# Transformer layers with mixed attention branches, dense and expert feed-forward blocks

A Trainium2 kernel in Tile, and a series of changes to it. Each change is traced through the code, then its result is given.

The kernel streams weight blocks through `Stream`, which loads each block and splits it into a rounded F32R part and a remainder; `mm3` then forms a product from three matmuls that accumulate in one PSUM bank. Bank tiles come from two pools through `pa` and `pb`, and ScalarE and VectorE move results to SBUF, with `evac_split` making the next F32R pair. Attention heads and decayed scores are traced a step at a time between the matmuls of other units: `later` and `beside` queue the steps, `tick` issues them, and `finished` drains the queues. `joined` traces the end of one block and the start of the next under a manual schedule for ScalarE and VectorE. Semaphores are generated from the tile accesses, and tiles of one tag share `bufs` slots.

## The kernel

This version passes the check below. Parts that the changes do not touch are left out, as marked.

~~~python
import math
from contextlib import ExitStack
import numpy as np
import concourse.bass as bass
import concourse.tile as tile
from concourse import mybir
from concourse._compat import with_exitstack
F32 = mybir.dt.float32
F32R = mybir.dt.float32r
BF16 = mybir.dt.bfloat16
U32 = mybir.dt.uint32
I32 = mybir.dt.int32
AF = mybir.ActivationFunctionType
ALU = mybir.AluOpType
AX = mybir.AxisListType
PSUM = bass.MemoryType.PSUM
D = 1024
S = 256
KD = D // 128
DFF = 2816
NE = 8
DFE = 3584
NCH = DFE // 512
NEG = -1e30
RAW, HI, LO, LAG = 2, 4, 4, 2
PRIO, PIECES, PM = 400, 2, 2
QK, ROPE, AVD, AVH = 1, 0, 1, 2
LAM_INIT = 0.8 - 0.6 * math.exp(-0.3 * 1)
ALPHA = 4.0 ** 0.25
MS = {mybir.EngineType.Activation, mybir.EngineType.DVE}
LOGEXP = "natural_log_exp_and_others"
C_ID, C_ONES, C_MISC, C_KEEP = 0, 128, 256, 288
C_F1, C_COSM, C_SINM, C_CAUS, C_F1E = 288, 288, 304, 320, 448
C_HM, C_HME = 448, 768
C_DA, C_COSD, C_SIND, C_DAE = 768, 768, 832, 896
C_RT, C_STRI, C_IOTA, C_N = 896, 896, 1024, 1152
P_QM, P_KM, P_QF, P_KF, P_QC, P_KC, P_HN, P_DN, P_BF, P_LAM, P_LB, P_RG, P_N = 0, 1, 2, 3, 4, 5, 6, 7, 8, 9, 13, 37, 69
def constants():
    c = np.zeros((128, C_N), np.float32)
    p = np.arange(128)
    pos = np.arange(S, dtype=np.float32)
    c[p, C_ID + p] = 1.0
    c[:, C_ONES:C_ONES + 128] = 1.0
    inv_m = (1.0 / (np.float32(500000.0) ** (np.arange(8, dtype=np.float32) * np.float32(2.0) / np.float32(16)))).astype(np.float32)
    inv_d = (np.float32(10000.0) ** (-np.arange(32, dtype=np.float32) / np.float32(32))).astype(np.float32)
    ang_m = (pos[None, :] * inv_m[:, None]).astype(np.float32)
    ang_d = (pos[None, :] * inv_d[:, None]).astype(np.float32)
    for t in range(2):
        tk = slice(t * 128, t * 128 + 128)
        c[:, C_COSM + 8 * t:C_COSM + 8 * t + 8] = np.cos(ang_m[:, tk]).T
        c[:, C_SINM + 8 * t:C_SINM + 8 * t + 8] = np.sin(ang_m[:, tk]).T
        c[:, C_COSD + 32 * t:C_COSD + 32 * t + 32] = np.cos(ang_d[:, tk]).T
        c[:, C_SIND + 32 * t:C_SIND + 32 * t + 32] = np.sin(ang_d[:, tk]).T
    c[:, C_STRI:C_STRI + 128] = (p[:, None] < p[None, :])
    c[:, C_IOTA:C_IOTA + 128] = p[None, :]
    c[:, C_CAUS:C_CAUS + 128] = np.where(p[None, :] <= p[:, None], 0.0, NEG)
    for i, b in enumerate((32, 16, 8, 4, 2)):
        t = p[p % b >= b // 2]
        c[:, C_HM + 64 * i:C_HM + 64 * (i + 1)] = (p[:, None] // b == t[None, :] // b) & (p[:, None] % b < b // 2)
    m = C_MISC
    c[8:16, m] = 1.0
    c[0:8, m + 1] = -1.0
    for h in range(8):
        c[h, m + 2 + h] = 1.0
        c[8 + h, m + 10 + h] = 1.0
    c[:, m + 18] = p % 64 < 16
    c[:, m + 19] = p % 64 >= 16
    c[:, m + 20:m + 28] = np.arange(8)[None, :]
    return c
def params(i):
    t = np.zeros((128, P_N), np.float32)
    for col, name in ((P_QM, "g_q_moba"), (P_KM, "g_k_moba"), (P_QF, "g_q_fox"), (P_KF, "g_k_fox")):
        t[0:64, col] = i[name][0]
        t[64:128, col] = i[name][0]
    t[:, P_QC] = i["g_q_mem"][0]
    t[:, P_KC] = i["g_k_mem"][0]
    t[:, P_HN] = i["hg_norm_g_2"]
    t[:, P_DN] = i["da_norm_g_2"]
    t[0:8, P_BF] = i["b_forget"][0]
    t[8:16, P_BF] = i["b_forget"][0]
    t[0:64, P_LAM:P_LAM + 4] = i["da_lam_2"].T
    t[:, P_LB:P_LB + 24] = i["hg_lb_2"].reshape(3, 8, 128).transpose(2, 0, 1).reshape(128, 24)
    t[:, P_RG:P_RG + 16] = i["g_q_moba"][0][0:16]
# ... lines 84 to 87 left out
    def cols8(w, c0, n):
        out.extend((w, None, 0, 8, c, 256) for c in range(c0, c0 + n, 256))
    def cols4(w, c0, n, rows=D):
        out.extend((w, None, k, 4, c, 512) for c in range(c0, c0 + n, 512) for k in range(0, rows, 512))
    def rows2(w, r0=0, n=D):
        out.extend((w, None, k, 2, 0, D) for k in range(r0, r0 + n, 256))
    def ffn(g, u, d):
        for f in range(0, DFF, 256):
            cols8(g, f, 256)
            cols8(u, f, 256)
            if f:
                rows2(d, f - 256, 256)
        rows2(d, DFF - 256, 256)
# ... lines 101 to 135 left out
class Stream:
# ... lines 137 to 143 left out
    def drop(self, pool):
        r = self.rings["r"]
        i = self.turn["r"] % len(r)
        self.rings["r"], self.turn["r"] = [p for p in r[i:] + r[:i] if p is not pool], 0
    def seek(self, i):
        self.n_load = self.n_split = self.n_use = i
    def grow(self, kind, more):
        self.turn[kind] = len(self.rings[kind])
        self.rings[kind] = self.rings[kind] + list(more)
    def _tile(self, kind, dtype):
# ... lines 154 to 156 left out
        return p.tile([128, 2048], dtype, tag="w" + kind, name="w" + kind, bufs=ring.count(p))
# ... lines 158 to 174 left out
    def ahead(self, n):
        while self.n_split < min(len(self.kinds), self.n_use + n):
            self._split()
    def get(self, ahead=None):
        self.ahead(len(self.rings["h"]) if ahead is None else ahead + 1)
        k = self.kinds[self.n_use][3]
        h, l = self.parts.pop(self.n_use)
        self.n_use += 1
        return (h.rearrange("p (k c) -> p k c", k=k), l.rearrange("p (k c) -> p k c", k=k))
@with_exitstack
def tile_kernel(ctx: ExitStack, tc: tile.TileContext, cst, par, wst, x, mem, g_mix, g_mem, g_ffn, w_forget,
                moe_w_router, ln_g, ln_b, out):
    nc = tc.nc
    V, A, T = nc.vector, nc.scalar, nc.tensor
    kinds, first_expert = plan()
    pool = lambda name, bufs=1, **k: ctx.enter_context(tc.tile_pool(name=name, bufs=bufs, **k))
    const = pool("const")
    wp = pool("wp")
    W = Stream(nc, wst, kinds, [wp] * RAW, [wp] * HI, [wp] * LO)
# ... lines 194 to 198 left out
    def pa(name="pa"):
        return psA.tile([128, 512], F32, tag="A", name=name)
    def pb(name="pb"):
        return psB.tile([128, 512], F32, tag="B", name=name)
    def half(ps):
        return ps.rearrange("p (b t) -> p b t", b=2)
    c1 = ctx.enter_context(ExitStack())
    f1 = c1.enter_context(tc.tile_pool(name="f1", bufs=1))
    cs = const.tile([128, C_KEEP], F32, name="cs")
    pr = const.tile([128, P_N], F32, name="pr")
    res = const.tile([128, 2, D], F32, name="res")
    identb = const.tile([128, 128], BF16, name="identb")
    causb = const.tile([128, 128], BF16, name="causb")
    cf = f1.tile([128, C_F1E - C_F1], F32, name="cf")
    memt = f1.tile([128, 2, D], F32, tag="mg", name="memt")
    wf = f1.tile([128, KD, 8], F32, name="wf")
    def bcast(sp, row):
        t = sp.tile([128, D], F32, tag="gb", name="gb", bufs=2)
        nc.sync.dma_start(out=t, in_=row.partition_broadcast(128))
        return t
    def bcast2(t, l, j):
        for c, row in enumerate((ln_g, ln_b)):
            nc.sync.dma_start(out=t[:, c * D:c * D + D], in_=row[l, j].partition_broadcast(128))
        return t[:, 0:D], t[:, D:2 * D]
    A.preload_act_table_set(LOGEXP)
    warm = f1.tile([128, 128], BF16, name="warm")
# ... lines 225 to 237 left out
    def logexp_after(ins):
        with tc.issue_after(ins.ins):
            A.preload_act_table_set(LOGEXP)
    def rstd_begin(ms, scale, eps):
        v, r = (sm.tile([128, 1], F32, tag=n, name=n, bufs=4) for n in ("nv", "nr"))
# ... lines 243 to 246 left out
    def rstd_end(v, r):
        w = sm.tile([128, 1], F32, tag="nw", name="nw", bufs=4)
# ... lines 249 to 252 left out
    def inv_sqrt(m, eps, between):
        v, r, w = (mo.tile([128, 2], F32, name=n) for n in ("iv", "ir", "iw"))
        i = mo.tile([128, 2], I32, name="ii")
# ... lines 256 to 267 left out
    def urgent():
        return tc.high_priority(offset=PRIO)
    def evac_split(hi, lo, ps):
        A.activation(out=hi, in_=ps, func=AF.Copy)
        V.tensor_tensor(lo, ps, hi.bitcast(F32), op=ALU.subtract)
    def new_x():
        return (act.tile([128, KD, S], F32R, tag="xh", name="xh"), act.tile([128, KD, S], F32R, tag="xl", name="xl"))
    def to_fm(X, src, t, c, bank):
        ps = bank("tp").rearrange("p (k c) -> p k c", k=4)
        for k in range(4):
            T.transpose(ps[:, k], src[:, k * 128:k * 128 + 128], ident)
        r, tk = slice(4 * c, 4 * c + 4), slice(t * 128, t * 128 + 128)
        return lambda: evac_split(X[0][:, r, tk], X[1][:, r, tk], ps)
    def mm3(ps, pairs, first=True, last=True, late=1, mid=None):
        n = len(pairs)
        for i, ((ah, al), (bh, bl)) in enumerate(pairs):
            T.matmul(ps, ah, bh, start=first and i == 0, stop=False)
            if late:
                T.matmul(ps, al, bh, start=False, stop=False)
            else:
                T.matmul(ps, ah, bl, start=False, stop=False)
        if mid is not None:
            mid()
        for i, ((ah, al), (bh, bl)) in enumerate(pairs):
            if late:
                T.matmul(ps, ah, bl, start=False, stop=last and i == n - 1)
            else:
                T.matmul(ps, al, bh, start=False, stop=last and i == n - 1)
    def rms_t(X, src, gb, t, bank, n2):
        st = sm.tile([128, 1], F32, tag="rst", name="rst")
# ... lines 298 to 304 left out
        def turned():
            for c in range(2):
                to_fm(X, n[:, c * 512:c * 512 + 512], t, c, bank)()
        return turned
    beside, soon, ready = [], [], []
    def later(fn, ticks, holds=True):
        soon.append([ticks, fn, holds])
    def tick():
        for s in soon:
            s[0] -= 1
        while soon and soon[0][0] < 0:
            soon.pop(0)[1]()
        while beside and not any(s[2] for s in soon):
            if callable(beside[0]):
                beside.pop(0)()
                return
            if next(beside[0], "end") != "end":
                return
            beside.pop(0)
    def finished():
        while soon or beside:
            tick()
        ready.clear()
    def fm_unit(X, nk=8, cols=256):
        wh, wl = W.get()
        outs = []
        for c2 in range(0, cols, 256):
            ps = half(pa("fm"))
            for b in range(2):
                c = slice(c2 + b * 128, c2 + b * 128 + 128)
                mm3(ps[:, b], [((wh[:, k, c], wl[:, k, c]), (X[0][:, k], X[1][:, k])) for k in range(nk)],
                    late=0)
                if nk == 8 or b:
                    tick()
            outs.append(ps)
        return outs
    def tok_cols(X, ahead=None):
        w = [W.get(ahead), W.get(ahead)]
        for t in range(2):
            tk = slice(t * 128, t * 128 + 128)
            ps = pa("tk")
            mm3(ps, [((X[0][:, k, tk], X[1][:, k, tk]), (w[k // 4][0][:, k % 4], w[k // 4][1][:, k % 4]))
                     for k in range(KD)], mid=tick)
            tick()
            yield t, ps
    def rows_acc(y, w, accs, t, first, last, cols=(0, 1)):
        tk = slice(t * 128, t * 128 + 128)
        for c in cols:
            cc = slice(c * 512, c * 512 + 512)
            mm3(accs[2 * t + c], [((y[0][:, k, tk], y[1][:, k, tk]), (w[0][:, k, cc], w[1][:, k, cc]))
                                  for k in range(2)], first, last)
    def blocks2(Y, u):
        return Y[0][:, 2 * u:2 * u + 2], Y[1][:, 2 * u:2 * u + 2]
    def out_proj(Y, accs, after=None):
        for u in range(2):
            w = W.get()
            while (soon or beside) and u not in ready:
                tick()
            for t in range(2):
                rows_acc(blocks2(Y, u), w, accs, t, u == 0, False)
                tick()
            if after is not None:
                after(u)
        w = [W.get(), W.get(2)]
        def tail(t):
            for c in range(2):
                for u in (2, 3):
                    rows_acc(blocks2(Y, u), w[u - 2], accs, t, False, u == 3, (c,))
        return tail
    def joined(tail, finish, start, between=None):
        with tc.manual_schedule(engines=MS):
            tail(0)
            finish(0)
            tail(1)
            if between is not None:
                between()
            rest0 = start(0)
            finish(1)
            W.ahead(1)
            rest1 = start(1)
            W.ahead(2)
            rest0()
            rest1()
    def ffn_begin(X, ff):
        U = (ff.tile([128, 2, S], F32R, tag="uh", name="uh"), ff.tile([128, 2, S], F32R, tag="ul", name="ul"))
        w = []
        def start(t):
            if t == 0:
                w.extend((W.get(0), W.get(0)))
            tk = slice(t * 128, t * 128 + 128)
            ps = half(pa("gu"))
            for i in range(2):
                mm3(ps[:, i], [((X[0][:, k, tk], X[1][:, k, tk]), (w[i][0][:, k], w[i][1][:, k]))
                               for k in range(KD)])
            def rest():
                sg = ff.tile([128, 2, S], F32, tag="sg", name="sg")
                A.activation(out=sg[:, 0], in_=ps[:, 0], func=AF.Silu)
                V.tensor_tensor(sg[:, 0], sg[:, 0], ps[:, 1], op=ALU.mult)
                tp = pb("tp").rearrange("p (k c) -> p k c", k=4)
                for k in range(2):
                    T.transpose(tp[:, k], sg[:, 0, k * 128:k * 128 + 128], ident)
                evac_split(U[0][:, :, tk], U[1][:, :, tk], tp[:, 0:2])
            return rest
        return start, U
    def ffn(X, U, accs, ff):
        prev = U
        for f in range(256, DFF, 256):
            U = (ff.tile([128, 2, S], F32R, tag="uh", name="uh"), ff.tile([128, 2, S], F32R, tag="ul", name="ul"))
            (pg,) = fm_unit(X)
            sg = ff.tile([128, 2, S], F32, tag="sg", name="sg")
            last_silu = A.activation(out=sg, in_=pg, func=AF.Silu)
            (pu,) = fm_unit(X)
            V.tensor_tensor(sg, sg, pu, op=ALU.mult)
            evac_split(U[0], U[1], sg)
            if f < DFF - 256:
                w = W.get()
                for t in range(2):
                    rows_acc(prev, w, accs, t, f == 256, False)
                prev = U
        logexp_after(last_silu)
        w = [W.get(), W.get(2)]
        def tail(t):
            for c in range(2):
                for y, wd, e in ((prev, w[0], False), (U, w[1], True)):
                    rows_acc(y, wd, accs, t, False, e, (c,))
        return tail
    Xm, X = new_x(), new_x()
    vc = f1.tile([128, 2, 512], F32, name="v", tag="v", bufs=2)
# ... lines 433 to 441 left out
    n2 = f1.tile([128, 2, D], F32, tag="th", name="nrm", bufs=1)
    tok = tok_cols(Xm)
    for t in range(2):
        rms_t(Xm, memt, gb_mem, t, pa, n2)()
        if t == 0:
            busy(24)
        A.activation(out=vc[:, t], in_=next(tok)[1], func=AF.Copy)
    V.tensor_copy(identb, ident)
    V.tensor_copy(causb, cf[:, C_CAUS - C_F1:C_CAUS - C_F1 + 128])
    gq = f1.tile([128, 6], F32, name="gq")
    V.tensor_copy(gq, pr[:, 0:6])
    for c in (P_QM, P_KM):
        V.tensor_scalar(out=gq[:, c:c + 1], in0=gq[:, c:c + 1], scalar1=plain, scalar2=rot, op0=ALU.mult, op1=ALU.add)
    for c, f in ((P_QM, 0.125), (P_QF, 0.125), (P_QC, 128.0 ** -0.5)):
        V.tensor_scalar(out=gq[:, c:c + 1], in0=gq[:, c:c + 1], scalar1=f, scalar2=None, op0=ALU.mult)
    rc = f1.tile([128, 2, 2, 2, 8], F32, name="rc")
    rs = f1.tile([128, 2, 2, 2, 8], F32, name="rs")
    for j in range(2):
        g = pr[:, P_RG + 16 * j:P_RG + 16 * j + 16].rearrange("p (e i) -> p e i", e=2)
        for t in range(2):
            co, si = (cf[:, c - C_F1 + 8 * t:c - C_F1 + 8 * t + 8] for c in (C_COSM, C_SINM))
            V.tensor_tensor(rc[:, j, t], g, co[:, None, :].to_broadcast([128, 2, 8]), op=ALU.mult)
            V.scalar_tensor_tensor(out=rs[:, j, t, 0], in0=g[:, 1], scalar=-1.0, in1=si, op0=ALU.mult, op1=ALU.mult)
            V.tensor_tensor(rs[:, j, t, 1], g[:, 0], si, op=ALU.mult)
    wfh = f1.tile([128, KD, 16], F32R, name="wfh")
    wfl = f1.tile([128, KD, 16], F32R, name="wfl")
    for j in range(2):
        evac_split(wfh[:, :, 8 * j:8 * j + 8], wfl[:, :, 8 * j:8 * j + 8], wf)
    def row_norms(ps, n, eps, tables=True):
        H = 512 // n
        vw = lambda a: a.rearrange("p (h d) -> p h d", h=H)
        sq = sm.tile([128, 512], F32, tag="sq", name="sq", bufs=2)
        with urgent():
            A.activation(out=sq, in_=ps, func=AF.Square)
            m, r, w = (sm.tile([128, 8], F32, tag=f"q{i}", name=f"q{i}", bufs=2)[:, 0:H] for i in range(3))
            V.tensor_reduce(out=m, in_=vw(sq), axis=AX.X, op=ALU.add)
            V.tensor_scalar(out=m, in0=m, scalar1=1.0 / n, scalar2=eps, op0=ALU.mult, op1=ALU.add)
            if tables:
                A.activation(out=r, in_=m, func=AF.Ln)
                A.activation(out=r, in_=r, func=AF.Exp, scale=-0.5)
            else:
                i = r.bitcast(I32)
                V.tensor_scalar(out=i, in0=m.bitcast(I32), scalar1=1, scalar2=None, op0=ALU.logical_shift_right)
                V.tensor_scalar(out=i, in0=i, scalar1=-1.0, scalar2=float(0x5f3759df), op0=ALU.mult, op1=ALU.add)
            for _ in range(1 if tables else 3):
                V.tensor_tensor(w, r, r, op=ALU.mult)
                V.scalar_tensor_tensor(out=w, in0=w, scalar=-0.5, in1=m, op0=ALU.mult, op1=ALU.mult)
                V.scalar_tensor_tensor(out=r, in0=w, scalar=1.5, in1=r, op0=ALU.add, op1=ALU.mult)
            V.tensor_tensor(vw(sq), vw(ps), r[:, :, None].to_broadcast([128, H, n]), op=ALU.mult)
        return sq
    def turned4(src):
        tp = pb("tp").rearrange("p (k c) -> p k c", k=4)
        for k in range(4):
            T.transpose(tp[:, k], src[:, k * 128:k * 128 + 128], ident)
        return tp
    def qk_norm(X, gcol, n, between=None):
        dst = f1.tile([128, 4, S], F32, name="qk", tag="qk", bufs=4)
        for t, ps in tok_cols(X):
            d = row_norms(ps, n, 1e-6)
            if gcol in (P_QM, P_KM):
                j = gcol - P_QM
                x = d.rearrange("p (h d) -> p h d", h=8)[:, :, 0:16].rearrange("p h (e i) -> p h e i", e=2)
                a, b = (f1.tile([128, 8, 2, 8], F32, tag=f"ro{i}", name=f"ro{i}", bufs=1) for i in range(2))
                V.tensor_tensor(a, x, rc[:, j, t][:, None].to_broadcast([128, 8, 2, 8]), op=ALU.mult)
                for e in range(2):
                    V.tensor_tensor(b[:, :, e], x[:, :, 1 - e], rs[:, j, t, e][:, None].to_broadcast([128, 8, 8]),
                                    op=ALU.mult)
                V.tensor_tensor(x, a, b, op=ALU.add)
            def rest(t=t, d=d):
                A.activation(out=dst[:, :, t * 128:t * 128 + 128], in_=turned4(d), func=AF.Copy,
                             scale=gq[:, gcol:gcol + 1])
            later(rest, QK)
            if between is not None:
                between(t)
        return dst
    def val(X):
        v = f1.tile([128, 2, 512], F32, name="v", tag="v", bufs=2)
        for t, ps in tok_cols(X):
            A.activation(out=v[:, t], in_=ps, func=AF.Copy)
        return v
    def scores(sp, q, k, causal, bias=None, bufs=3, bank=None):
        n0 = 128 if causal else S
        ps = (bank or pb)("sc")[:, 0:n0 + S]
        P = sp.tile([128, 512], F32, name="P", tag="P", bufs=bufs)[:, 0:n0 + S]
        nmx = sm.tile([128, 2], F32, tag="nmx", name="nmx", bufs=4)
        sums = sm.tile([128, 2], F32, tag="sums", name="sums", bufs=4)
# ... lines 528 to 540 left out
    def attention(Y, nh, dh, q, k, v, causal, bias=None):
        hb = 128 // dh
        n0 = 128 if causal else S
        halves = ((0, slice(0, n0)), (1, slice(n0, n0 + S)))
        P, pt, yp = {}, {}, None
        def begin(h):
            P[h], rs = scores(f1, q(h), k(h), causal, bias(h) if bias is not None else None, bufs=3, bank=pa)
            for t, c in halves:
                V.tensor_scalar(out=P[h][:, c], in0=P[h][:, c], scalar1=rs[:, t:t + 1], scalar2=None, op0=ALU.mult)
        def turn(h):
            p = P.pop(h)
            pT = pb("pT").rearrange("p (c t) -> p c t", c=4)
            T.transpose(pT[:, 0], p[:, 0:128], ident)
            T.transpose(pT[:, 1], p[:, n0:n0 + 128], ident)
            T.transpose(pT[:, 2], p[:, n0 + 128:n0 + 256], ident)
            if not causal:
                T.transpose(pT[:, 3], p[:, 128:256], ident)
            pt[h] = f1.tile([128, 4, 128], F32, tag="pt", name="pt", bufs=2)
            n = 3 if causal else 4
            A.activation(out=pt[h][:, 0:n], in_=pT[:, 0:n], func=AF.Copy)
        def weigh(h, yp):
            r = h % (2 * hb)
            o = yp[(h % hb) * dh:(h % hb) * dh + dh, r // hb]
            hv = slice(h * dh, h * dh + dh)
            p = pt.pop(h)
            T.matmul(o, v[:, 0, hv], p[:, 0:2], start=True, stop=False)
            T.matmul(o[:, 128:256], v[:, 1, hv], p[:, 2], start=False, stop=causal)
            if not causal:
                T.matmul(o[:, 0:128], v[:, 1, hv], p[:, 3], start=False, stop=True)
            if r == 2 * hb - 1:
                b2 = h // hb - 1
                evac_split(Y[0][:, b2:b2 + 2], Y[1][:, b2:b2 + 2], yp)
        def step(i):
            nonlocal yp
            h = i - LAG - 1
            if h >= 0:
                if h % (2 * hb) == 0:
                    yp = half(pb("yp"))
                weigh(h, yp)
            if 0 <= i - LAG < nh:
                turn(i - LAG)
            if i < nh:
                begin(i)
        beside.extend(lambda i=i: step(i) for i in range(nh + LAG + 1))
    def pair(t):
        return lambda h: t[64 * (h % 2):64 * (h % 2) + 64, h // 2]
    n2 = f1.tile([128, 2, D], F32, tag="th", name="nrm", bufs=1)
    turned = [rms_t(X, res, gb_mix, t, pa, n2) for t in range(2)]
    kc = qk_norm(Xm, P_KC, 128, lambda t: turned[t]())
    qc = qk_norm(X, P_QC, 128)
    yc = new_x()
    attention(yc, 4, 128, lambda h: qc[:, h], lambda h: kc[:, h], vc, False)
    qm = qk_norm(X, P_QM, 64)
    km = qk_norm(X, P_KM, 64)
    vm = val(X)
    finished()
    ym = f1.tile([128, 4, S], F32R, name="yh"), f1.tile([128, 4, S], F32R, name="yl")
    attention(ym, 8, 64, pair(qm), pair(km), vm, True)
    mg = f1.tile([128, KD, S], F32, name="mg", tag="mg")
    def branch(Y, first=False):
        th = f1.tile([128, KD, S], F32, name="th", tag="th", bufs=1)
        for u in range(4):
            (ps,) = fm_unit(X)
            A.activation(out=th[:, 2 * u:2 * u + 2], in_=ps, func=AF.Copy)
        logexp_after(A.activation(out=th, in_=th, func=AF.Sigmoid))
        for u in range(2):
            for j, ps in enumerate(fm_unit(Y, nk=4, cols=512)):
                sl = slice(4 * u + 2 * j, 4 * u + 2 * j + 2)
                if first:
                    V.tensor_tensor(mg[:, sl], th[:, sl], ps, op=ALU.mult)
                else:
                    V.tensor_tensor(th[:, sl], th[:, sl], ps, op=ALU.mult)
                    V.tensor_tensor(mg[:, sl], mg[:, sl], th[:, sl], op=ALU.add)
    branch(yc, True)
    qf = qk_norm(X, P_QF, 64)
    kf = qk_norm(X, P_KF, 64)
    fp = pb("fp")[0:16, 0:S]
    mm3(fp, [((wfh[:, k], wfl[:, k]), (X[0][:, k], X[1][:, k])) for k in range(KD)])
    fx = f1.tile([16, S], F32, name="fx")
    fa = f1.tile([16, S], F32, name="fa")
    cum = f1.tile([16, S], F32, name="cum")
    V.tensor_scalar(out=fx, in0=fp, scalar1=pr[0:16, P_BF:P_BF + 1], scalar2=None, op0=ALU.add)
    A.activation(out=fa, in_=fx, func=AF.Abs)
    A.activation(out=fa, in_=fa, func=AF.Exp, scale=-1.0)
    A.activation(out=fa, in_=fa, func=AF.Ln, bias=1.0)
    V.scalar_tensor_tensor(out=fx, in0=fx, scalar=0.0, in1=fa, op0=ALU.min, op1=ALU.subtract)
    V.tensor_tensor_scan(out=cum, data0=cs[0:16, C_ONES:C_ONES + 1].to_broadcast([16, S]), data1=fx, initial=0.0,
                         op0=ALU.mult, op1=ALU.add)
    def fox_bias(h):
        m = C_MISC
        fq = f1.tile([16, S], F32, name="fq", tag="fq", bufs=1)
        fk = f1.tile([16, S], F32, name="fk", tag="fk", bufs=1)
        V.tensor_scalar(out=fq, in0=cum, scalar1=cs[0:16, m:m + 1], scalar2=cs[0:16, m + 2 + h:m + 3 + h],
                        op0=ALU.mult, op1=ALU.add)
        V.tensor_scalar(out=fk, in0=cum, scalar1=cs[0:16, m + 1:m + 2], scalar2=cs[0:16, m + 10 + h:m + 11 + h],
                        op0=ALU.mult, op1=ALU.add)
        return fq, fk
    vf = val(X)
    finished()
    yf = new_x()
    attention(yf, 8, 64, pair(qf), pair(kf), vf, True, fox_bias)
    branch(ym)
    finished()
    branch(yf)
    Y = new_x()
    for u in range(4):
        y = blocks2(Y, u)
        evac_split(y[0], y[1], mg[:, 2 * u:2 * u + 2])
    c1.close()
    c2 = ctx.enter_context(ExitStack())
    ff = c2.enter_context(tc.tile_pool(name="f2", bufs=2, reuse_waits="tile"))
    gb_ffn = bcast(ff, g_ffn)
    n2 = ff.tile([128, 2, D], F32, name="nrm", bufs=1)
    accs = [pb("acc") for _ in range(4)]
    tail = out_proj(Y, accs)
    X = new_x()
    start, U = ffn_begin(X, ff)
    def add_res(accs, t, c):
        cc = slice(c * 512, c * 512 + 512)
        V.tensor_tensor(res[:, t, cc], accs[2 * t + c], res[:, t, cc], op=ALU.add)
        return res[:, t, cc]
    def finish(t):
        for c in range(2):
            add_res(accs, t, c)
        rms_t(X, res, gb_ffn, t, pa, n2)()
    joined(tail, finish, start)
    wr = mo.tile([128, KD, 8], F32, name="wrt")
    nc.sync.dma_start(out=wr, in_=moe_w_router)
    ct = mo.tile([128, C_N - C_RT], F32, name="ct")
    nc.sync.dma_start(out=ct, in_=cst[:, C_RT:C_N])
    stri = ct[:, C_STRI - C_RT:C_STRI - C_RT + 128]
    iota = ct[:, C_IOTA - C_RT:C_IOTA - C_RT + 128]
    iota8 = cs[:, C_MISC + 20:C_MISC + 28]
    R = mo.tile([128, KD, 16], F32R, name="wrh")
    evac_split(R[:, :, 0:8], R[:, :, 8:16], wr)
    acc2 = [pb("acc") for _ in range(4)]
    tail = ffn(X, U, acc2, ff)
    X2 = new_x()
    def finish(t):
        for c in range(2):
            to_fm(X2, add_res(acc2, t, c), t, c, pa)()
    def ln_t(X, accs, gb, bb, bank, t):
        st = sm.tile([128, 2, 6], F32, tag="bst", name="bst")
        mv = sm.tile([128, 2], F32, tag="bmv", name="bmv")
        cols = [slice(c * 512, c * 512 + 512) for c in range(2)]
        for c, cc in enumerate(cols):
            V.scalar_tensor_tensor(out=res[:, t, cc], in0=res[:, t, cc], scalar=ALPHA, in1=accs[2 * t + c],
                                   op0=ALU.mult, op1=ALU.add)
            V.bn_stats(out=st[:, c], in_=res[:, t, cc])
        V.bn_aggr(out=mv, in_=st)
        v, r = rstd_begin(mv[:, 1:2], 1.0, 1e-5)
        for cc in cols:
            V.scalar_tensor_tensor(out=res[:, t, cc], in0=res[:, t, cc], scalar=mv[:, 0:1], in1=gb[:, cc],
                                   op0=ALU.subtract, op1=ALU.mult)
        r = rstd_end(v, r)
        place = []
        for c, cc in enumerate(cols):
            V.scalar_tensor_tensor(out=res[:, t, cc], in0=res[:, t, cc], scalar=r, in1=bb[:, cc], op0=ALU.mult,
                                   op1=ALU.add)
            place.append(to_fm(X, res[:, t, cc], t, c, bank))
        for p in place:
            p()
    def val8(v, X, c, ahead=None):
        tok = tok_cols(X, ahead)
        def start(t):
            ps = next(tok)[1]
            return lambda: A.activation(out=v[:, t, c * 512:c * 512 + 512], in_=ps, func=AF.Copy)
        return start
    ch = ctx.enter_context(ExitStack())
    hp = q0 = start = None
    def open_hp():
        nonlocal hp, q0, start
        c2.close()
        hp = ch.enter_context(tc.tile_pool(name="hp", bufs=1, reuse_waits="tile"))
        q0 = hp.tile([128, 4, S], F32, name="hq", tag="hq", bufs=2)
        tok = tok_cols(X2, 0)
        def start(t):
            ps = next(tok)[1]
            def rest():
                g = sm.tile([128, 512], F32, name="qs", tag="sq", bufs=2)
                A.activation(out=g, in_=ps, func=AF.Sigmoid)
                V.tensor_tensor(g, g, ps, op=ALU.mult)
                later(lambda: A.activation(out=q0[:, :, t * 128:t * 128 + 128], in_=turned4(g), func=AF.Copy), 0)
            return rest
    joined(tail, finish, lambda t: start(t), open_hp)
    v = hp.tile([128, 2, D], F32, name="v8")
    X = X2
    hc = hp.tile([128, C_HME - C_HM], F32, name="hcs")
    nc.sync.dma_start(out=hc, in_=cst[:, C_HM:C_HME])
    lbr = pr[:, P_LB:P_LB + 24].rearrange("p (r h) -> p r h", r=3)
    le = hp.tile([128, 3, 8], F32, name="le")
    lb = hp.tile([128, 8], F32, name="lb")
    om = hp.tile([128, 8], F32, name="om")
    V.tensor_tensor(lb, lbr[:, 0], lbr[:, 1], op=ALU.max)
    V.tensor_tensor(lb, lb, lbr[:, 2], op=ALU.max)
    V.tensor_tensor(le, lbr, lb[:, None, :].to_broadcast([128, 3, 8]), op=ALU.subtract)
    A.activation(out=le, in_=le, func=AF.Exp)
    V.tensor_tensor(lb, le[:, 0], le[:, 1], op=ALU.add)
# ... lines 739 to 741 left out
    V.tensor_scalar(out=om, in0=lb, scalar1=-1.0, scalar2=1.0, op0=ALU.mult, op1=ALU.add)
    gh = pr[:, P_HN:P_HN + 1]
    def query_forget(hf, begun=None):
        k, F = (hp.tile([128, 4, S], F32, name=n, tag=n, bufs=2) for n in ("hk", "hf"))
        q = begun or hp.tile([128, 4, S], F32, name="hq", tag="hq", bufs=2)
# ... lines 747 to 759 left out
    def decayed_scores(sc, q, k, F):
        sq = hp.tile([128, 8, 128], F32, name="ssq", tag="ssq", bufs=2)
        cross = hp.tile([128, 4, 128], F32, name="scr", tag="scr", bufs=2)
        def product(ps, st, Q):
            for h in range(4):
                T.matmul(ps[:, h], k[:, h, st * 128:st * 128 + 128], Q[:, h], start=True, stop=True)
        for st in range(2):
            ps = pb("lv").rearrange("p (h t) -> p h t", h=4)
            product(ps, st, q[:, :, st * 128:st * 128 + 128])
            V.tensor_tensor(sq[:, 4 * st:4 * st + 4], ps, ident[:, None, :].to_broadcast([128, 4, 128]), op=ALU.mult)
        yield
        Q = hp.tile([128, 4, S], F32, name="hQ", tag="hQ", bufs=2)
        V.tensor_tensor(Q, q, F, op=ALU.mult)
        dec, b, i = F, 1, 4
        while 2 * b < S:
            ps = pb("lv").rearrange("p (h t) -> p h t", h=8)
            for st in range(2):
                product(ps[:, 4 * st:4 * st + 4], st,
                        Q[:, :, st * 128:st * 128 + 128].rearrange("p h (n e b) -> p h n e b", e=2, b=b)[:, :, :, 1])
            if 2 * b >= 64:
                for r in range(0, 128, 2 * b):
                    A.activation(out=sq[r:r + b, :, r + b:r + 2 * b], in_=ps[r:r + b, :, r // 2:r // 2 + b], func=AF.Copy)
            else:
                mk = hc[:, 64 * i:64 * i + 64].bitcast(U32).rearrange("p (n b) -> p n b", b=b)
                V.copy_predicated(out=sq.rearrange("p h (n e b) -> p h n e b", e=2, b=b)[:, :, :, 1],
                                  mask=mk[:, None].to_broadcast([128, 8, 64 // b, b]),
                                  data=ps.rearrange("p h (n b) -> p h n b", b=b))
            n = 4 * S // (2 * b)
            vw = lambda t: t.rearrange("p h (n e b) -> p (h n) e b", e=2, b=b)
            dv = dec.rearrange("p h (n e) -> p (h n) e", e=2)
            V.tensor_tensor(vw(Q)[:, :, 1], vw(Q)[:, :, 1], dv[:, :, 0:1].to_broadcast([128, n, b]), op=ALU.mult)
            V.tensor_tensor(vw(k)[:, :, 0], vw(k)[:, :, 0], dv[:, :, 1:2].to_broadcast([128, n, b]), op=ALU.mult)
            nd = hp.tile([128, 4, S // (2 * b)], F32, name="nd", tag=f"nd{b}", bufs=1)
            V.tensor_tensor(nd.rearrange("p h n -> p (h n)"), dv[:, :, 0], dv[:, :, 1], op=ALU.mult)
            dec, b, i = nd, 2 * b, i - 1
            yield
        ps = pb("lv").rearrange("p (h t) -> p h t", h=4)
        product(ps, 0, Q[:, :, 128:256])
        A.activation(out=cross, in_=ps, func=AF.Copy)
        sc.append((sq, cross))
    gate = hp.tile([128, KD, S], F32, name="gate")
    Y = new_x()
    sc = []
    def weighed(u):
        sq, cross = sc[u // 2]
        ps = pb("ov")
        op = ps.rearrange("p (b t d) -> p b t d", b=2, t=2)
        for b in range(2):
            h = 2 * u + b
            hv = slice(h * 128, h * 128 + 128)
            T.matmul(op[:, b, 0], sq[:, h % 4], v[:, 0, hv], start=True, stop=True)
            T.matmul(op[:, b, 1], cross[:, h % 4], v[:, 0, hv], start=True, stop=False)
            T.matmul(op[:, b, 1], sq[:, 4 + h % 4], v[:, 1, hv], start=False, stop=True)
        d = row_norms(ps, 128, 1e-5, False)
        def rest():
            y, g = blocks2(Y, u), gate[:, 2 * u:2 * u + 2]
            yp = turned4(d).rearrange("p (b t) c -> p b (t c)", b=2)
            V.scalar_tensor_tensor(out=g, in0=yp, scalar=gh, in1=g, op0=ALU.mult, op1=ALU.mult)
            evac_split(y[0], y[1], g)
            ready.append(u)
        later(rest, AVH, False)
    def value_half(c):
        start = val8(v, X, c)
        for t in range(2):
            start(t)()
    first = query_forget(0, q0)
    beside.extend((lambda: None, decayed_scores(sc, *first)))
    value_half(0)
    second = query_forget(1)
    beside.extend((lambda: None, decayed_scores(sc, *second), lambda: weighed(0), lambda: weighed(1)))
    value_half(1)
    for u in range(4):
        (ps,) = fm_unit(X)
        last = A.activation(out=gate[:, 2 * u:2 * u + 2], in_=ps, func=AF.Sigmoid)
    logexp_after(last)
    beside.extend((lambda: weighed(2), lambda: weighed(3)))
    acc3 = [pa("acc") for _ in range(4)]
    c3 = ctx.enter_context(ExitStack())
    wln = wx = ff = gb = bb = None
    def open_ffn(u):
        nonlocal wln, wx, ff, gb, bb
        if u == 1:
            finished()
# ... lines 843 to 845 left out
            ff = c3.enter_context(tc.tile_pool(name="f3", bufs=2, reuse_waits="tile"))
            gb, bb = bcast2(ff.tile([128, 2 * D], F32, name="gb", bufs=1), 0, 0)
    tail = out_proj(Y, acc3, open_ffn)
    X3 = new_x()
    start, U = ffn_begin(X3, ff)
    joined(tail, lambda t: ln_t(X3, acc3, gb, bb, pb, t), start)
    W.grow("r", [wx] * 3)
    gb2, bb2 = bcast2(wln.tile([128, 2048], F32, tag="wr", name="gb", bufs=1), 0, 1)
# ... lines 854 to 859 left out
    def roped(scale, ahead=None):
        d = da.tile([128, 4, S], F32, name="dq", tag="dq", bufs=3)
        tok = tok_cols(X4, ahead)
        def start(t):
            ps = next(tok)[1]
            def rest():
                vw = lambda a: a.rearrange("p (h e i) -> p h e i", e=2, i=32)
                a = sm.tile([128, 512], F32, tag="sq", name="ra", bufs=2)
                b = da.tile([128, 512], F32, name="rb", tag="rb", bufs=1)
                co, si = (cd[:, c - C_DA + 32 * t:c - C_DA + 32 * t + 32] for c in (C_COSD, C_SIND))
                with urgent():
                    V.tensor_tensor(vw(a), vw(ps), co[:, None, None].to_broadcast([128, 8, 2, 32]), op=ALU.mult)
                    V.scalar_tensor_tensor(out=vw(b)[:, :, 0], in0=vw(ps)[:, :, 1], scalar=-1.0,
                                           in1=si[:, None].to_broadcast([128, 8, 32]), op0=ALU.mult, op1=ALU.mult)
                    V.tensor_tensor(vw(b)[:, :, 1], vw(ps)[:, :, 0], si[:, None].to_broadcast([128, 8, 32]),
                                    op=ALU.mult)
                    V.tensor_tensor(a, a, b, op=ALU.add)
                later(lambda: A.activation(out=d[:, :, t * 128:t * 128 + 128], in_=turned4(a), func=AF.Copy,
                                           scale=scale), ROPE)
            return rest
        return start, d
    def open_da():
        nonlocal dp, da, cd, first
        c3.close()
        dp = cd_.enter_context(tc.tile_pool(name="da", bufs=1, reuse_waits="tile"))
        da = ca.enter_context(tc.tile_pool(name="da2", bufs=1, reuse_waits="tile"))
        cd = da.tile([128, C_DAE - C_DA], F32, name="cd")
# ... lines 887 to 889 left out
    X = X4
    gb, bb = bcast2(wln.tile([128, 2048], F32, tag="wr", name="gb", bufs=1), 1, 0)
    AT = dp.tile([128, 8, 384], F32, name="AT")
    v = dp.tile([128, 2, D], F32, name="v8")
    nl = dp.tile([128, 1], F32, name="nl")
    gd = dp.tile([128, 1], F32, name="gd")
    lam = da.tile([64, 2], F32, name="lam")
# ... lines 897 to 901 left out
    le2 = da.tile([128, 2], F32, name="le2")
# ... lines 903 to 906 left out
    Y = new_x()
# ... lines 908 to 976 left out
    lg, m8, M0, M, G, rk = (mo.tile([128, 2, 8], F32, name=n) for n in ("lg", "m8", "M0", "M", "G", "rk"))
    i8 = mo.tile([128, 2, 8], U32, name="i8")
    fi = mo.tile([128, 2, 2], F32, name="fi")
    gt = mo.tile([128, 2, 2], F32, name="gt")
# ... lines 981 to 1009 left out
    def silu(ps):
        sg = sm.tile([128, 512], F32, name="sg", tag="sq", bufs=2)
        A.activation(out=sg, in_=ps, func=AF.Silu)
        return sg
    def slots(e, base):
        Pm = mp.tile([128, 2, 128], F32, name="Pm", tag="Pm", bufs=1)
        r = rk[:, :, e]
        if base:
            r = mp.tile([128, 2], F32, name="rb", tag="rb", bufs=1)
# ... lines 1019 to 1022 left out
    def gather(Pm):
        x2 = act.tile([128, 2, KD, 128], F32R, name="xe", tag="xh")
# ... lines 1025 to 1033 left out
    def back(Pm, e):
# ... lines 1035 to 1040 left out
        PT = mp.tile([128, 2, 128], F32R, name="PT", tag="PT", bufs=1)
        gs = mp.tile([128, 1], F32, name="gs", tag="gs", bufs=1)
# ... lines 1043 to 1045 left out
    macc = act.tile([128, 2, D], F32, name="macc", tag="xl")
    yy = act.tile([128, 2, D], F32R, name="yy", tag="xl")
    fst = mo.tile([128, 2, 2, 6], F32, name="fst")
    cmax = mo.tile([128, 1], F32, name="cmax")
    cint = mo.tile([128, 1], I32, name="cint")
# ... lines 1051 to 1067 left out
    def expert(sl, e, nxt, late, begun=None):
        Pm, xe = sl
        accs = ret = prev = turn = None
        def features(turn, U=None):
            U = U or (sm.tile([128, 4, 128], F32R, name="uh", tag="r2", bufs=1),
                 mp.tile([128, 4, 128], F32R, name="ul", tag="ul", bufs=1))
# ... lines 1074 to 1084 left out
        def scaled(n):
            cc = slice(n * 512, n * 512 + 512)
            if nxt is None:
                exact[n] = sm.tile([128, 512], F32, name="ye", tag="sq", bufs=2)
# ... lines 1089 to 1105 left out
        for c in range(NCH + 1):
# ... lines 1107 to 1109 left out
            elif c < NCH:
                for g in range(2):
# ... lines 1112 to 1118 left out
                    if g == 0:
                        sg = sm.tile([128, 512], F32, name="sg", tag="sq", bufs=2)
# ... lines 1121 to 1126 left out
            if c == NCH - 1:
                if nxt is None:
                    W.ahead(2)
                    x2 = act.tile([128, 2, 4, 128], F32R, name="ue", tag="xh")
# ... lines 1131 to 1169 left out
    with tc.manual_schedule(engines=MS):
# ... lines 1171 to 1194 left out
        gbf, bbf = bcast2(wln.tile([128, 2048], F32, tag="wr", name="gb", bufs=1), 1, 1)
# ... lines 1196 to 1199 left out
    mv = mo.tile([128, 2, 2], F32, name="mv")
# ... lines 1201 to 1222 left out
    def rows(w):
        return np.ascontiguousarray(w.reshape(KD, 128, -1).transpose(1, 0, 2))
# ... lines 1225 to 1228 left out
def kernel(**inputs):
# ... lines 1230 to 1233 left out
    args = [nc.dram_tensor(n, a.shape, mybir.dt.from_np(a.dtype), kind="ExternalInput").ap()
            for n, a in arrays.items()]
    args.append(nc.dram_tensor("out_0_dram", (S, D), F32, kind="ExternalOutput").ap())
# ... lines 1237 to 1241 left out
~~~

## The check

Each version is built for the chip and then run in the instruction-level simulator with its race detector on. The run must end, and the outputs must be finite and agree with the reference within bounds. A version can fail by a data race (a PSUM bank conflict among them), a semaphore race, a deadlock, NaN or inf, wrong values, a read of memory that it has not written, or a refusal by the build. The simulator fills memory that was never written with NaN and refuses most reads of bytes that still belong to an earlier tile. Tile gives a tile its slot at its first write; tiles of one tag take their slots in the order in which the code first writes them, while other ready work may be reordered; a deadlock over slots is found when the kernel is built.

## Change 1, to the kernel above

~~~diff
--- before.py
+++ after.py
@@ -58,11 +58,12 @@
         t = p[p % b >= b // 2]
         c[:, C_HM + 64 * i:C_HM + 64 * (i + 1)] = (p[:, None] // b == t[None, :] // b) & (p[:, None] % b < b // 2)
     m = C_MISC
-    c[8:16, m] = 1.0
-    c[0:8, m + 1] = -1.0
-    for h in range(8):
-        c[h, m + 2 + h] = 1.0
-        c[8 + h, m + 10 + h] = 1.0
+    for r in (0, 32):
+        c[r + 8:r + 16, m] = 1.0
+        c[r:r + 8, m + 1] = -1.0
+        for h in range(8):
+            c[r + h, m + 2 + h] = 1.0
+            c[r + 8 + h, m + 10 + h] = 1.0
     c[:, m + 18] = p % 64 < 16
     c[:, m + 19] = p % 64 >= 16
     c[:, m + 20:m + 28] = np.arange(8)[None, :]
@@ -76,8 +77,7 @@
     t[:, P_KC] = i["g_k_mem"][0]
     t[:, P_HN] = i["hg_norm_g_2"]
     t[:, P_DN] = i["da_norm_g_2"]
-    t[0:8, P_BF] = i["b_forget"][0]
-    t[8:16, P_BF] = i["b_forget"][0]
+    t[0:48, P_BF] = np.tile(i["b_forget"][0], 6)
     t[0:64, P_LAM:P_LAM + 4] = i["da_lam_2"].T
     t[:, P_LB:P_LB + 24] = i["hg_lb_2"].reshape(3, 8, 128).transpose(2, 0, 1).reshape(128, 24)
     t[:, P_RG:P_RG + 16] = i["g_q_moba"][0][0:16]
@@ -463,9 +463,9 @@
             V.tensor_tensor(rc[:, j, t], g, co[:, None, :].to_broadcast([128, 2, 8]), op=ALU.mult)
             V.scalar_tensor_tensor(out=rs[:, j, t, 0], in0=g[:, 1], scalar=-1.0, in1=si, op0=ALU.mult, op1=ALU.mult)
             V.tensor_tensor(rs[:, j, t, 1], g[:, 0], si, op=ALU.mult)
-    wfh = f1.tile([128, KD, 16], F32R, name="wfh")
-    wfl = f1.tile([128, KD, 16], F32R, name="wfl")
-    for j in range(2):
+    wfh = f1.tile([128, KD, 48], F32R, name="wfh")
+    wfl = f1.tile([128, KD, 48], F32R, name="wfl")
+    for j in range(6):
         evac_split(wfh[:, :, 8 * j:8 * j + 8], wfl[:, :, 8 * j:8 * j + 8], wf)
     def row_norms(ps, n, eps, tables=True):
         H = 512 // n
@@ -594,7 +594,7 @@
     km = qk_norm(X, P_KM, 64)
     vm = val(X)
     finished()
-    ym = f1.tile([128, 4, S], F32R, name="yh"), f1.tile([128, 4, S], F32R, name="yl")
+    ym = tuple(f1.tile([128, 4, S], F32R, name="ym", tag="gb", bufs=2) for _ in range(2))
     attention(ym, 8, 64, pair(qm), pair(km), vm, True)
     mg = f1.tile([128, KD, S], F32, name="mg", tag="mg")
     def branch(Y, first=False):
@@ -614,25 +614,28 @@
     branch(yc, True)
     qf = qk_norm(X, P_QF, 64)
     kf = qk_norm(X, P_KF, 64)
-    fp = pb("fp")[0:16, 0:S]
+    fp = pb("fp")[0:48, 0:S]
     mm3(fp, [((wfh[:, k], wfl[:, k]), (X[0][:, k], X[1][:, k])) for k in range(KD)])
-    fx = f1.tile([16, S], F32, name="fx")
-    fa = f1.tile([16, S], F32, name="fa")
-    cum = f1.tile([16, S], F32, name="cum")
-    V.tensor_scalar(out=fx, in0=fp, scalar1=pr[0:16, P_BF:P_BF + 1], scalar2=None, op0=ALU.add)
+    fx = f1.tile([48, S], F32, name="fx")
+    fa = f1.tile([48, S], F32, name="fa")
+    cum = f1.tile([48, S], F32, name="cum")
+    V.tensor_scalar(out=fx, in0=fp, scalar1=pr[0:48, P_BF:P_BF + 1], scalar2=None, op0=ALU.add)
     A.activation(out=fa, in_=fx, func=AF.Abs)
     A.activation(out=fa, in_=fa, func=AF.Exp, scale=-1.0)
     A.activation(out=fa, in_=fa, func=AF.Ln, bias=1.0)
     V.scalar_tensor_tensor(out=fx, in0=fx, scalar=0.0, in1=fa, op0=ALU.min, op1=ALU.subtract)
-    V.tensor_tensor_scan(out=cum, data0=cs[0:16, C_ONES:C_ONES + 1].to_broadcast([16, S]), data1=fx, initial=0.0,
+    V.tensor_tensor_scan(out=cum, data0=cs[0:48, C_ONES:C_ONES + 1].to_broadcast([48, S]), data1=fx, initial=0.0,
                          op0=ALU.mult, op1=ALU.add)
+    parts = f1.tile([48, S], F32R, name="parts")
+    A.activation(out=parts, in_=cum, func=AF.Copy)
+    V.tensor_tensor(parts[32:48], cum[32:48], parts[32:48].bitcast(F32), op=ALU.subtract)
     def fox_bias(h):
         m = C_MISC
-        fq = f1.tile([16, S], F32, name="fq", tag="fq", bufs=1)
-        fk = f1.tile([16, S], F32, name="fk", tag="fk", bufs=1)
-        V.tensor_scalar(out=fq, in0=cum, scalar1=cs[0:16, m:m + 1], scalar2=cs[0:16, m + 2 + h:m + 3 + h],
+        fq = f1.tile([48, S], F32R, name="fq", tag="fq", bufs=1)
+        fk = f1.tile([48, S], F32R, name="fk", tag="fk", bufs=1)
+        V.tensor_scalar(out=fq, in0=parts.bitcast(F32), scalar1=cs[0:48, m:m + 1], scalar2=cs[0:48, m + 2 + h:m + 3 + h],
                         op0=ALU.mult, op1=ALU.add)
-        V.tensor_scalar(out=fk, in0=cum, scalar1=cs[0:16, m + 1:m + 2], scalar2=cs[0:16, m + 10 + h:m + 11 + h],
+        V.tensor_scalar(out=fk, in0=parts.bitcast(F32), scalar1=cs[0:48, m + 1:m + 2], scalar2=cs[0:48, m + 10 + h:m + 11 + h],
                         op0=ALU.mult, op1=ALU.add)
         return fq, fk
     vf = val(X)
~~~

The change computes the forget gates on 48 rows, splits `cum` into a rounded part and a remainder in `parts` for F32R `fq` and `fk`, and gives `ym` the `gb` tag. Two things are to be checked: whether `fq` and `fk` weight rounded rows 0:16 and remainder rows 32:48 once each and rows 16:32 by zero, and whether the `gb` slots are free when `ym` is first written.

`parts` is first the F32R copy of `cum` on 48 rows, then `V.tensor_tensor(parts[32:48], ...)` leaves the remainder in rows 32 to 47. The selectors stand at `r` 0 and 32 and `c` starts as zeros, so the rows weigh one, zero, one. A `gb` slot is 4 KiB per partition, the size of one `ym` tile; the last calls handed `gb_mix`, in `turned`, are issued before `ym` exists, so both slots come free.

For an odd head `pair(qf)` and `pair(kf)` take partitions 64 to 127: a 64-row tile of the array at row 64. `fq` and `fk` start at partition 0, and 48 rows need two 32-row strips: a 64-row tile at row 0. Sixteen rows had been a 32-row tile, another mode.

The Trainium skill's TensorE page lets matmuls in distinct row groups run concurrently; its PSUM page forbids different row tiles of one mode in one bank and quadrant at once. Head 1's score and bias products both write the `sc` bank of `scores`, and no wait holds the bias product for the score product, so they race.

Verdict: it fails with a data race.

Result: the version failed with a data race.

~~~text
PsumBankConflict: PSUM bank conflict (core 0): PE WRITE(sc_1998) and the earlier PE WRITE(sc_1998) both use PSUM bank 3, partitions 0-31, and nothing orders them: the earlier instruction is PE instruction #1173 and engine PE is only synchronized with PE instructions through #1148. PSUM collision: two Tensor Engine matmuls from different row tiles (stationary operands at SBUF partitions 64 and 0, tiling mode 64x128) write the same PSUM bank quadrant (partitions 0-127 and 0-127) without ordering. The PE array runs different row tiles of one tiling mode concurrently; on trn2 this is NRT error 1004 (PSUM_COLLISION) at 4 or more fp32 columns per matmul and silently wrong sums at 1-2 columns. Order the two with a semaphore wait, or put them on different banks. (neuron-cc's scheduler fences such pairs, in a pass concourse does not run; Tile serializes the accesses to each PSUM bank.)
[cut]
~~~

## Change 2, to the kernel above

This one passes the check and is taken as given; a later change starts from it.

~~~diff
--- before.py
+++ after.py
@@ -58,11 +58,12 @@
         t = p[p % b >= b // 2]
         c[:, C_HM + 64 * i:C_HM + 64 * (i + 1)] = (p[:, None] // b == t[None, :] // b) & (p[:, None] % b < b // 2)
     m = C_MISC
-    c[8:16, m] = 1.0
-    c[0:8, m + 1] = -1.0
-    for h in range(8):
-        c[h, m + 2 + h] = 1.0
-        c[8 + h, m + 10 + h] = 1.0
+    for r in (0, 64):
+        c[r + 8:r + 16, m] = 1.0
+        c[r:r + 8, m + 1] = -1.0
+        for h in range(8):
+            c[r + h, m + 2 + h] = 1.0
+            c[r + 8 + h, m + 10 + h] = 1.0
     c[:, m + 18] = p % 64 < 16
     c[:, m + 19] = p % 64 >= 16
     c[:, m + 20:m + 28] = np.arange(8)[None, :]
@@ -76,8 +77,7 @@
     t[:, P_KC] = i["g_k_mem"][0]
     t[:, P_HN] = i["hg_norm_g_2"]
     t[:, P_DN] = i["da_norm_g_2"]
-    t[0:8, P_BF] = i["b_forget"][0]
-    t[8:16, P_BF] = i["b_forget"][0]
+    t[0:80, P_BF] = np.tile(i["b_forget"][0], 10)
     t[0:64, P_LAM:P_LAM + 4] = i["da_lam_2"].T
     t[:, P_LB:P_LB + 24] = i["hg_lb_2"].reshape(3, 8, 128).transpose(2, 0, 1).reshape(128, 24)
     t[:, P_RG:P_RG + 16] = i["g_q_moba"][0][0:16]
~~~

## Change 3, on top of change 2

~~~diff
--- before.py
+++ after.py
@@ -463,10 +463,9 @@
             V.tensor_tensor(rc[:, j, t], g, co[:, None, :].to_broadcast([128, 2, 8]), op=ALU.mult)
             V.scalar_tensor_tensor(out=rs[:, j, t, 0], in0=g[:, 1], scalar=-1.0, in1=si, op0=ALU.mult, op1=ALU.mult)
             V.tensor_tensor(rs[:, j, t, 1], g[:, 0], si, op=ALU.mult)
-    wfh = f1.tile([128, KD, 16], F32R, name="wfh")
-    wfl = f1.tile([128, KD, 16], F32R, name="wfl")
-    for j in range(2):
-        evac_split(wfh[:, :, 8 * j:8 * j + 8], wfl[:, :, 8 * j:8 * j + 8], wf)
+    wfh = f1.tile([128, KD, 10, 8], F32R, name="wfh")
+    wfl = f1.tile([128, KD, 10, 8], F32R, name="wfl")
+    evac_split(wfh, wfl, wf[:, :, None].to_broadcast([128, KD, 10, 8]))
     def row_norms(ps, n, eps, tables=True):
         H = 512 // n
         vw = lambda a: a.rearrange("p (h d) -> p h d", h=H)
@@ -594,7 +593,7 @@
     km = qk_norm(X, P_KM, 64)
     vm = val(X)
     finished()
-    ym = f1.tile([128, 4, S], F32R, name="yh"), f1.tile([128, 4, S], F32R, name="yl")
+    ym = tuple(f1.tile([128, 4, S], F32R, name="ym", tag="gb", bufs=2) for _ in range(2))
     attention(ym, 8, 64, pair(qm), pair(km), vm, True)
     mg = f1.tile([128, KD, S], F32, name="mg", tag="mg")
     def branch(Y, first=False):
@@ -614,25 +613,29 @@
     branch(yc, True)
     qf = qk_norm(X, P_QF, 64)
     kf = qk_norm(X, P_KF, 64)
-    fp = pb("fp")[0:16, 0:S]
-    mm3(fp, [((wfh[:, k], wfl[:, k]), (X[0][:, k], X[1][:, k])) for k in range(KD)])
-    fx = f1.tile([16, S], F32, name="fx")
-    fa = f1.tile([16, S], F32, name="fa")
-    cum = f1.tile([16, S], F32, name="cum")
-    V.tensor_scalar(out=fx, in0=fp, scalar1=pr[0:16, P_BF:P_BF + 1], scalar2=None, op0=ALU.add)
+    fp = pb("fp")[0:80, 0:S]
+    mm3(fp, [((wfh[:, k].rearrange("p a b -> p (a b)"), wfl[:, k].rearrange("p a b -> p (a b)")), (X[0][:, k], X[1][:, k]))
+             for k in range(KD)])
+    fx = f1.tile([80, S], F32, name="fx")
+    fa = f1.tile([80, S], F32, name="fa")
+    cum = f1.tile([80, S], F32, name="cum")
+    V.tensor_scalar(out=fx, in0=fp, scalar1=pr[0:80, P_BF:P_BF + 1], scalar2=None, op0=ALU.add)
     A.activation(out=fa, in_=fx, func=AF.Abs)
     A.activation(out=fa, in_=fa, func=AF.Exp, scale=-1.0)
     A.activation(out=fa, in_=fa, func=AF.Ln, bias=1.0)
     V.scalar_tensor_tensor(out=fx, in0=fx, scalar=0.0, in1=fa, op0=ALU.min, op1=ALU.subtract)
-    V.tensor_tensor_scan(out=cum, data0=cs[0:16, C_ONES:C_ONES + 1].to_broadcast([16, S]), data1=fx, initial=0.0,
+    V.tensor_tensor_scan(out=cum, data0=cs[0:80, C_ONES:C_ONES + 1].to_broadcast([80, S]), data1=fx, initial=0.0,
                          op0=ALU.mult, op1=ALU.add)
+    parts = f1.tile([80, S], F32R, name="parts")
+    A.activation(out=parts, in_=cum, func=AF.Copy)
+    V.tensor_tensor(parts[64:80], cum[64:80], parts[64:80].bitcast(F32), op=ALU.subtract)
     def fox_bias(h):
         m = C_MISC
-        fq = f1.tile([16, S], F32, name="fq", tag="fq", bufs=1)
-        fk = f1.tile([16, S], F32, name="fk", tag="fk", bufs=1)
-        V.tensor_scalar(out=fq, in0=cum, scalar1=cs[0:16, m:m + 1], scalar2=cs[0:16, m + 2 + h:m + 3 + h],
+        fq = f1.tile([80, S], F32R, name="fq", tag="fq", bufs=1)
+        fk = f1.tile([80, S], F32R, name="fk", tag="fk", bufs=1)
+        V.tensor_scalar(out=fq, in0=parts.bitcast(F32), scalar1=cs[0:80, m:m + 1], scalar2=cs[0:80, m + 2 + h:m + 3 + h],
                         op0=ALU.mult, op1=ALU.add)
-        V.tensor_scalar(out=fk, in0=cum, scalar1=cs[0:16, m + 1:m + 2], scalar2=cs[0:16, m + 10 + h:m + 11 + h],
+        V.tensor_scalar(out=fk, in0=parts.bitcast(F32), scalar1=cs[0:80, m + 1:m + 2], scalar2=cs[0:80, m + 10 + h:m + 11 + h],
                         op0=ALU.mult, op1=ALU.add)
         return fq, fk
     vf = val(X)
~~~

The change computes the forget gates on 80 rows from a broadcast `wf`, splits `cum` into `parts` for F32R `fq` and `fk`, and puts `ym` under the `gb` tag. Two things are to be checked: whether remainder rows 64:80 of `parts` meet the selector constants and rows 16:64 get zero weight, and whether both `gb` slots are released before `ym` is first written.

`wf` is broadcast to ten copies of 8 columns, so `fp` has 80 rows, and `P_BF` holds the tiled bias on the same 80. `A.activation(out=parts, in_=cum, func=AF.Copy)` rounds every row; the subtraction on `parts[64:80]` then leaves the remainder there. The selectors stand at rows 0 to 15 and 64 to 79. For head `h`, rows `h` and `8 + h` give the rounded difference, and rows `64 + h` and `72 + h` add the remainder's. Rows 16 to 63 hold finite values times zero plus zero. Eighty rows need a full 128-row tile, so the 64-row tile of an odd head is of another mode.

`bcast` tiles under `gb` take 4 KiB per partition in two slots, and `ym` is two tiles of 4 × 256 × 4 bytes, the same size. The last calls handed `gb_mix` are in `turned`, before `kc`. `ym` is first written by `evac_split` in `weigh` at head 3, later in the code. Those reads need nothing of `ym`, so both slots come free.

Verdict: it passes the check.

Result: the version passed the check.

## Change 4, on top of change 3

~~~diff
--- before.py
+++ after.py
@@ -23,6 +23,7 @@
 NCH = DFE // 512
 NEG = -1e30
 RAW, HI, LO, LAG = 2, 4, 4, 2
+FINE = 4
 PRIO, PIECES, PM = 400, 2, 2
 QK, ROPE, AVD, AVH = 1, 0, 1, 2
 LAM_INIT = 0.8 - 0.6 * math.exp(-0.3 * 1)
@@ -325,7 +326,7 @@
         while soon or beside:
             tick()
         ready.clear()
-    def fm_unit(X, nk=8, cols=256):
+    def fm_unit(X, nk=8, cols=256, mid=None):
         wh, wl = W.get()
         outs = []
         for c2 in range(0, cols, 256):
@@ -371,15 +372,18 @@
                 for u in (2, 3):
                     rows_acc(blocks2(Y, u), w[u - 2], accs, t, False, u == 3, (c,))
         return tail
-    def joined(tail, finish, start, between=None):
+    def joined(tail, finish, start, between=None, early=False):
         with tc.manual_schedule(engines=MS):
             tail(0)
             finish(0)
             tail(1)
             if between is not None:
                 between()
+            if early:
+                later(lambda: finish(1), 0)
             rest0 = start(0)
-            finish(1)
+            if not early:
+                finish(1)
             W.ahead(1)
             rest1 = start(1)
             W.ahead(2)
@@ -680,8 +684,9 @@
     tail = ffn(X, U, acc2, ff)
     X2 = new_x()
     def finish(t):
-        for c in range(2):
-            to_fm(X2, add_res(acc2, t, c), t, c, pa)()
+        place = [to_fm(X2, add_res(acc2, t, c), t, c, pa) for c in range(2)]
+        for p in place:
+            p()
     def ln_t(X, accs, gb, bb, bank, t):
         st = sm.tile([128, 2, 6], F32, tag="bst", name="bst")
         mv = sm.tile([128, 2], F32, tag="bmv", name="bmv")
@@ -725,7 +730,7 @@
                 V.tensor_tensor(g, g, ps, op=ALU.mult)
                 later(lambda: A.activation(out=q0[:, :, t * 128:t * 128 + 128], in_=turned4(g), func=AF.Copy), 0)
             return rest
-    joined(tail, finish, lambda t: start(t), open_hp)
+    joined(tail, finish, lambda t: start(t), open_hp, True)
     v = hp.tile([128, 2, D], F32, name="v8")
     X = X2
     hc = hp.tile([128, C_HME - C_HM], F32, name="hcs")
@@ -800,6 +805,7 @@
         product(ps, 0, Q[:, :, 128:256])
         A.activation(out=cross, in_=ps, func=AF.Copy)
         sc.append((sq, cross))
+        yield
     gate = hp.tile([128, KD, S], F32, name="gate")
     Y = new_x()
     sc = []
@@ -832,7 +838,7 @@
     beside.extend((lambda: None, decayed_scores(sc, *second), lambda: weighed(0), lambda: weighed(1)))
     value_half(1)
     for u in range(4):
-        (ps,) = fm_unit(X)
+        (ps,) = fm_unit(X, mid=tick if u >= FINE else None)
         last = A.activation(out=gate[:, 2 * u:2 * u + 2], in_=ps, func=AF.Sigmoid)
     logexp_after(last)
     beside.extend((lambda: weighed(2), lambda: weighed(3)))
~~~

The change queues `finish(1)` to run inside `start(0)` in one `joined` call, places both halves after both adds, ends `decayed_scores` with a `yield`, and adds an unused `mid` argument. Two things are to be checked: whether `X2` for the second token half is written before `start(1)` reads it, and whether the shifted `weighed` calls still get their `sq` slots and written `gate` blocks.

`later(lambda: finish(1), 0)` appends an entry with count 0 to `soon`, which has been empty since `finished()` before `branch(yf)`. `start(0)` enters `tok_cols`, whose `mm3` has `mid=tick`: the count falls to -1 and `finish(1)` is issued between the two passes. The open product reads only tokens 0 to 127 of `X2`. `acc3` shows that four `pa` tiles can be live together, so the open `tk` and the two `tp` of `finish(1)` fit. Both `evac_split` calls for tokens 128 to 255 are thus traced before `rest1 = start(1)` reads them, and the accesses order them.

The last `yield` ends a tick after `sc.append`, so each generator gives way one tick later. `beside` is first in, first out, so `sc` is filled before `weighed` indexes it. No `rest` moves earlier, while the `gate` writes stay where they were, so a block that was written still is. `row_norms` has two `sq` slots; a third `weighed` waits for the transposes in the first `rest`, which need only that first tile, the constant `ident` and a `pb` bank. `out_proj` ticks until `ready` holds `u`, and `finished()` drains the rest. `u >= FINE` never holds for `u` below 4.

Verdict: it passes the check.

Result: the version passed the check.

## Change 5, on top of change 3

~~~diff
--- before.py
+++ after.py
@@ -23,6 +23,7 @@
 NCH = DFE // 512
 NEG = -1e30
 RAW, HI, LO, LAG = 2, 4, 4, 2
+FINE = 4
 PRIO, PIECES, PM = 400, 2, 2
 QK, ROPE, AVD, AVH = 1, 0, 1, 2
 LAM_INIT = 0.8 - 0.6 * math.exp(-0.3 * 1)
@@ -325,7 +326,7 @@
         while soon or beside:
             tick()
         ready.clear()
-    def fm_unit(X, nk=8, cols=256):
+    def fm_unit(X, nk=8, cols=256, mid=None):
         wh, wl = W.get()
         outs = []
         for c2 in range(0, cols, 256):
@@ -333,7 +334,7 @@
             for b in range(2):
                 c = slice(c2 + b * 128, c2 + b * 128 + 128)
                 mm3(ps[:, b], [((wh[:, k, c], wl[:, k, c]), (X[0][:, k], X[1][:, k])) for k in range(nk)],
-                    late=0)
+                    late=0, mid=mid)
                 if nk == 8 or b:
                     tick()
             outs.append(ps)
@@ -371,15 +372,18 @@
                 for u in (2, 3):
                     rows_acc(blocks2(Y, u), w[u - 2], accs, t, False, u == 3, (c,))
         return tail
-    def joined(tail, finish, start, between=None):
+    def joined(tail, finish, start, between=None, early=False):
         with tc.manual_schedule(engines=MS):
             tail(0)
             finish(0)
             tail(1)
             if between is not None:
                 between()
+            if early:
+                later(lambda: finish(1), 0)
             rest0 = start(0)
-            finish(1)
+            if not early:
+                finish(1)
             W.ahead(1)
             rest1 = start(1)
             W.ahead(2)
@@ -680,8 +684,9 @@
     tail = ffn(X, U, acc2, ff)
     X2 = new_x()
     def finish(t):
-        for c in range(2):
-            to_fm(X2, add_res(acc2, t, c), t, c, pa)()
+        place = [to_fm(X2, add_res(acc2, t, c), t, c, pa) for c in range(2)]
+        for p in place:
+            p()
     def ln_t(X, accs, gb, bb, bank, t):
         st = sm.tile([128, 2, 6], F32, tag="bst", name="bst")
         mv = sm.tile([128, 2], F32, tag="bmv", name="bmv")
@@ -725,7 +730,7 @@
                 V.tensor_tensor(g, g, ps, op=ALU.mult)
                 later(lambda: A.activation(out=q0[:, :, t * 128:t * 128 + 128], in_=turned4(g), func=AF.Copy), 0)
             return rest
-    joined(tail, finish, lambda t: start(t), open_hp)
+    joined(tail, finish, lambda t: start(t), open_hp, True)
     v = hp.tile([128, 2, D], F32, name="v8")
     X = X2
     hc = hp.tile([128, C_HME - C_HM], F32, name="hcs")
~~~

The change queues `finish(1)` to run inside `start(0)` in one `joined` call, places both column halves after both adds, and passes an optional `mid` from `fm_unit` to `mm3`. Two things are to be checked: whether the queued `finish(1)` is issued before `start(1)` reads its half of `X2`, and whether the `pa` banks suffice while the first `tk` accumulation is still open.

No `later` or `beside` entry is made between `finished()` before `branch(yf)` and this `joined`, so `soon` holds only `finish(1)`, with count 0. `start(0)` runs `tok_cols`, and `mm3` calls `mid=tick` after its first pass. That tick takes the count to -1 and issues `finish(1)`, adds, transposes and `evac_split` calls, for tokens 128 to 255. `rest1 = start(1)` comes after `start(0)` has returned, so its matmuls follow the writes they depend on.

Four `acc3` tiles of `pa` and four `accs` tiles of `pb` are each live together, and PSUM has eight banks, so `pa` has four. The order of `pa` tiles is two `tp` of `finish(0)`, the open `tk`, two `tp` of `finish(1)`, then the second `tk`. The fifth reuses a bank whose `evac_split` was issued in `finish(0)` and waits on nothing in the open group. At most three banks are in use inside that group. A transpose clears written-bits in its own bank only, so the `tk` sum carries on. All callers of `fm_unit` leave `mid` as `None`.

Verdict: it passes the check.

Result: the version passed the check.

## Change 6, on top of change 3

~~~diff
--- before.py
+++ after.py
@@ -58,7 +58,7 @@
         t = p[p % b >= b // 2]
         c[:, C_HM + 64 * i:C_HM + 64 * (i + 1)] = (p[:, None] // b == t[None, :] // b) & (p[:, None] % b < b // 2)
     m = C_MISC
-    for r in (0, 64):
+    for r in (0, 32):
         c[r + 8:r + 16, m] = 1.0
         c[r:r + 8, m + 1] = -1.0
         for h in range(8):
@@ -680,8 +680,9 @@
     tail = ffn(X, U, acc2, ff)
     X2 = new_x()
     def finish(t):
-        for c in range(2):
-            to_fm(X2, add_res(acc2, t, c), t, c, pa)()
+        place = [to_fm(X2, add_res(acc2, t, c), t, c, pa) for c in range(2)]
+        for p in place:
+            p()
     def ln_t(X, accs, gb, bb, bank, t):
         st = sm.tile([128, 2, 6], F32, tag="bst", name="bst")
         mv = sm.tile([128, 2], F32, tag="bmv", name="bmv")
~~~

The change moves the second copy of the forget-gate selector constants from row 64 to row 32, and makes `finish` issue both adds and transposes before either `evac_split`. Two things are to be checked: whether the two `tp` banks held by `finish` fit among the `pa` slots, and whether the selected rows of `parts` sum to `cum` in the products of `fq` and `fk`.

`finish` now holds two `tp` tiles until its `place` loop. `acc3` keeps four `pa` tiles live and `accs` four of `pb`, which fills the eight banks, so `pa` has four. Around `finish(1)` the tiles are the first `tk`, two `tp` and the second `tk`: four. The `tp` tiles of `finish(0)` are read by its own `evac_split` calls, issued earlier, so the banks suffice.

`wfh` repeats the gate weights ten times and `P_BF` is tiled alike, so `parts` first holds the rounded `cum` in every group of 8 rows. Only `parts[64:80]` is then overwritten with the remainder. The selectors stand at rows 0 to 15 and 32 to 47. For head `h`, rows `h` and `8 + h` of `fq` and `fk` multiply to rounded `cum` at the query minus rounded `cum` at the key. Rows `32 + h` and `40 + h` hold the same rounded values and give that difference again. Rows 64 to 79 have selector zero, so the remainder drops out. The bias in `scores` is twice the rounded decay, and `yf` is finite but wrong.

Verdict: it gives wrong values.

Result: the version gave wrong values.

~~~text
output 0 (1, 256, 1024): relative error 1.067e-01 (under 2e-2 is asked for); farthest at (0, 172, 703): -0.5198394060134888 for -1.3776347637176514
~~~
